# A change to a kernel

A Trainium2 kernel in raw Bass. Each change is traced through the code before it is run; then its result is given, and at the end why.

## The inputs

From the reference program:

~~~python
D_MODEL = 1024
BATCH = 1
SEQ = 512
DEPTH = 2
N_MIXERS = 4
DN_ALPHA = (2.0 * DEPTH) ** 0.25
DN_BETA = (8.0 * DEPTH) ** -0.25
LN_EPS = 1e-5
GDN_HEADS = 8
GDN_DK = D_MODEL // GDN_HEADS
GDN_DV = D_MODEL // GDN_HEADS
GDN_CONV = 4
GDN_CHUNK = 64
RET_HEADS = 4
RET_DK = D_MODEL // RET_HEADS
RET_DV = 2 * D_MODEL // RET_HEADS
RET_CHUNK = 128
RET_ROPE_BASE = 10000.0
GMLP_CHUNK = 128
GMLP_WIDTH = 2 * D_MODEL
GMLP_GROUPS = 8
SB_HEADS = 16
SB_DH = D_MODEL // SB_HEADS
SB_BLOCK = 128
FFN_HIDDEN = ((8 * D_MODEL // 3 + 255) // 256) * 256
FFN_CONV = 3
F32 = jnp.float32
DEPTH_2 = 1
HG_HEADS = 4
HG_HD = 128
HG_WIDTH = HG_HEADS * HG_HD
HG_CHUNK = 64
NSA_HEADS = 8
NSA_KV_HEADS = 2
NSA_HD = 64
NSA_GROUP = NSA_HEADS // NSA_KV_HEADS
NSA_WIDTH = NSA_HEADS * NSA_HD
NSA_KV_WIDTH = NSA_KV_HEADS * NSA_HD
N_BRANCH = 3
CMP_BLOCK = 32
CMP_STRIDE = 16
CMP_HIDDEN = 256
SLC_BLOCK = 64
SLC_TOPK = 16
SLC_Q_CHUNK = 64
WIN = 512
WIN_Q_BLOCK = 128
ROPE_DIM = NSA_HD // 4
def setup_inputs(seed=0):
    out = dict(first_inputs(seed))
    for name, value in second_inputs(seed + 1).items():
        if name != "x":
            out[name + "_2"] = value
    return out
def setup_inputs(seed=0):
    import zlib
    import numpy as np
    out = dict(_drawn_inputs(seed))
    spreads = {}
    factors = {'cond_b': 8.0,
     'ada_b': 4.429,
     'ffn_conv_b': 8.0,
     'gdn_norm_w': 8.0,
     'norm1_g_2': 6.833,
     'hg_norm_g_2': 22.073,
     'q_norm_g_2': 93.804,
     'k_norm_g_2': 30.593,
     'pe_cmp_2': 200.0,
     'norm2_g_2': 20.198,
     'conv_b_2': 20.775}
    for name, (base, spread) in spreads.items():
        noise = np.random.default_rng([zlib.crc32(name.encode()), seed]).standard_normal(out[name].shape)
        drawn = base * np.exp(spread * noise) if base else spread * noise
        out[name] = __import__('jax').numpy.asarray(drawn.astype(out[name].dtype))
    for name, factor in factors.items():
        out[name] = (out[name] * factor).astype(out[name].dtype)
    return out
~~~

## The kernel

This version passes the check below. Parts that the changes do not touch are left out, as marked.

~~~python
from contextlib import ExitStack
import numpy as np
import concourse.bass as bass
from concourse import mybir
ACT = mybir.ActivationFunctionType
ALU = mybir.AluOpType
F32 = mybir.dt.float32
I32 = mybir.dt.int32
AX = mybir.AxisListType.X
P = 128
D = 1024
T = 512
KC = D // P
NT = T // P
TH = T // 2
# ... lines 16 to 19 left out
FC = FF // P
GH = 8
RH, RDK, RDV = 4, 256, 512
# ... lines 23 to 28 left out
SLOTS = 3
SLOT = 4096
# ... lines 31 to 34 left out
    def tick(self, *name):
        self.n += 1
        if name:
            self.plan[(self.engine, *name)] = self.n
        return 1
    def mark(self, *name):
        self.plan[(self.engine, *name)] = self.n
# ... lines 42 to 72 left out
def program(nc, dr, out, plan):
    loads = load_order()
    load_at = {key: n for n, key in enumerate(loads)}
    with ExitStack() as ctx:
# ... lines 77 to 80 left out
        B = [ctx.enter_context(nc.psum_tensor(f"bank{i}", [P, 512], F32)) for i in range(8)]
        B4 = [b[:, :].rearrange("p (i c) -> p i c", c=P) for b in B]
        pe_done, act_done, dve_done, pool_done = (sem(n) for n in ("pe_done", "act_done", "dve_done", "pool_done"))
        ring_full = [sem(f"ring_full{s}") for s in range(SLOTS)]
# ... lines 85 to 92 left out
        PE, AC, DV, PO = (Steps(plan, e) for e in ("pe", "act", "dve", "pool"))
        DONE = {"pe": pe_done, "act": act_done, "dve": dve_done, "pool": pool_done}
        def at(*name):
            return plan.get(name, 1)
        ring = sb("ring", [P, SLOTS, SLOT])
        XT = sb("XT", [P, KC, T])
        HT = sb("HT", [P, KC, T])
        arena = sb("arena", [P, 26000])
# ... lines 101 to 107 left out
        mod1 = sb("mod1", [P, 3, 48])
# ... lines 109 to 115 left out
        wab = sb("wab", [P, KC, 64])
# ... lines 117 to 119 left out
        def region(offset, *shape):
            size = int(np.prod(shape))
            v = arena[:, offset:offset + size]
            if len(shape) == 2:
                v = v.rearrange("p (a b) -> p a b", b=shape[1])
            if len(shape) == 3:
                v = v.rearrange("p (a b c) -> p a b c", b=shape[1], c=shape[2])
            return v
# ... lines 128 to 131 left out
        def begin(eng, me, stage):
            n = stages.index(stage) if stage in stages else (stages.append(stage) or len(stages) - 1)
            if n and eng is not None:
                for other, steps in (("pe", PE), ("act", AC), ("dve", DV), ("pool", PO)):
                    v = plan.get((other, "end", stages[n - 1]), 0)
                    if v:
                        eng.wait_ge(DONE[other], v)
        def slot_of(pe, key):
            n = load_at[key]
            pe.wait_ge(ring_full[n % SLOTS], 16 * (n // SLOTS + 1))
            return ring[:, n % SLOTS, :]
# ... lines 143 to 146 left out
        def used(key):
            PE.mark("used", load_at[key])
# ... lines 149 to 206 left out
        squares = [region(19456 + n * T, T) for n in range(2)]
        rstd = region(18944, T)
        mean2 = region(18432, T)
        x_sum, sq_sum = mean2, rstd
        def pe_residual(pe, tag, key_of, kc, src, per_load, has_mean, has_squares=True):
            begin(pe, "pe", tag)
            for n in range(KC):
                w = units(pe, key_of(n // per_load), kc)
                bank = B[n % 2]
                if n >= 2:
                    pe.wait_ge(dve_done, at("dve", tag, "res", n - 2))
                for k in range(kc):
                    last = nc.tensor.matmul(bank[:, :], w[:, n % per_load, k, :], src(k), start=(k == 0), stop=(k == kc - 1))
                last.then_inc(pe_done, PE.tick(tag, "proj", n))
                if n % per_load == per_load - 1:
                    used(key_of(n // per_load))
            pe_sums(pe, tag, KC - 1, has_mean, has_squares)
        def pe_sums(pe, tag, last_chunk, has_mean, has_squares):
            if has_mean:
                pe.wait_ge(dve_done, at("dve", tag, "x_sum", KC - 2))
                nc.tensor.matmul(B[2][:, :], ones[:, 1, :], x_sum, start=True, stop=False)
            if has_squares:
                pe.wait_ge(dve_done, at("dve", tag, "sq_sum", KC - 2))
                nc.tensor.matmul(B[3][:, :], ones[:, 1, :], sq_sum, start=True, stop=False)
            if has_mean:
                pe.wait_ge(dve_done, at("dve", tag, "res", last_chunk))
                nc.tensor.matmul(B[2][:, :], ones[:, 1, :], XT[:, last_chunk, :], start=False, stop=True)
            if has_squares:
                pe.wait_ge(act_done, at("act", tag, "square", KC - 1))
                nc.tensor.matmul(B[3][:, :], ones[:, 1, :], squares[(KC - 1) % 2], start=False, stop=True)\
                    .then_inc(pe_done, PE.tick(tag, "sums", KC - 1))
            PE.mark("end", tag)
        def act_residual(act, tag):
            begin(act, "act", tag)
            for n in range(KC):
                act.wait_ge(dve_done, at("dve", tag, "res", n))
                if n >= 2:
                    act.wait_ge(dve_done, at("dve", tag, "sq_sum", max(n - 2, 1)))
                nc.scalar.activation(squares[n % 2], XT[:, n, :], ACT.Square).then_inc(act_done, AC.tick(tag, "square", n))
            AC.mark("end", tag)
# ... lines 247 to 255 left out
        def pe_up(pe, i):
# ... lines 257 to 268 left out
            def m1(j):
                A11, A12, A21, A22, Bg, Bx = operands(j)
# ... lines 271 to 273 left out
            def m2(j):
                A11, A12, A21, A22, Bg, Bx = operands(j)
                pe.wait_ge(act_done, at("act", tag, "m1", j))
                product(j, "M2", Bg[:, 0:TH], A12, HT[:, 4:8, 0:TH], False, 4 if j == 0 else None)
            def m7(j):
                A11, A12, A21, A22, Bg, Bx = operands(j)
# ... lines 280 to 285 left out
            def rest(j):
                A11, A12, A21, A22, Bg, Bx = operands(j)
                S1, S2, S4 = up_S[j % 2]
                pe.wait_ge(dve_done, at("dve", tag, "S1", j))
                product(j, "M5", Bg[:, TH:T], S1, up_T[0], True)
                pe.wait_ge(act_done, at("act", tag, "m7", j))
                if j == 0:
                    pe.wait_ge(dve_done, at("dve", tag, "T4"))
                product(j, "M4", Bx[:, 0:TH], A22, up_T[3], False)
                if j >= 2:
                    pe.wait_ge(dve_done, at("dve", tag, "U2", j - 2))
                pe.wait_ge(dve_done, at("dve", tag, "S4", j))
                product(j, "M6", Bx[:, TH:T], S2, up_T[1], True)
                pe.wait_ge(dve_done, at("dve", tag, "t", j))
                product(j, "M3", Bg[:, TH:T], S4, HT[:, 4:8, TH:T], False)
# ... lines 301 to 316 left out
        def pe_down(pe, i, has_mean, has_squares=True):
# ... lines 318 to 326 left out
            for p in range(KC // 2):
                wa, wb = (slot_of(pe, ("down", i, 2 * p + n))[:, 0:FC * P].rearrange("p (k n) -> p k n", n=P) for n in range(2))
                Bg, Bx = B[p % 2], B[4 + p % 2]
# ... lines 330 to 366 left out
        def act_down(act, i, has_squares=True):
            tag = f"down{i}"
            begin(None, None, tag)
            def square(m):
                act.wait_ge(dve_done, at("dve", tag, "res", ORDER[m]))
                if m >= 2:
                    act.wait_ge(dve_done, at("dve", tag, "sq_sum", max(m - 2, 1)))
                nc.scalar.activation(squares[m % 2], XT[:, ORDER[m], :], ACT.Square).then_inc(act_done, AC.tick(tag, "square", m))
# ... lines 375 to 390 left out
        def down_weights(dve, i, p):
            tag = f"down{i}"
            wa, wb = (ring[:, load_at[("down", i, 2 * p + n)] % SLOTS, 0:FC * P].rearrange("p (k n) -> p k n", n=P) for n in range(2))
            A11, A12, A21, A22 = wa[:, 0:KH2, :], wa[:, KH2:FC, :], wb[:, 0:KH2, :], wb[:, KH2:FC, :]
            def first():
# ... lines 396 to 398 left out
                nc.vector.tensor_tensor(dn_S1, A21, A22, ALU.add).then_inc(dve_done, DV.tick(tag, "S1", p))
                nc.vector.tensor_tensor(A21, A11, A21, ALU.subtract).then_inc(dve_done, DV.tick(tag, "S3", p))
# ... lines 401 to 404 left out
                nc.vector.tensor_tensor(dn_S2, dn_S1, A11, ALU.subtract).then_inc(dve_done, DV.tick(tag, "S2", p))
# ... lines 406 to 409 left out
                nc.vector.tensor_tensor(dn_S4, A12, dn_S2, ALU.subtract).then_inc(dve_done, DV.tick(tag, "S4", p))
# ... lines 411 to 413 left out
        def dve_down(dve, i, gate, mi, has_mean, has_squares=True):
            tag = f"down{i}"
            g = mod1 if mi < 2 else mod
            n_sum = [0]
            def add(n, half, src, gated, name=None):
                cols = (slice(0, TH), slice(TH, T), slice(0, T))[half]
                x = XT[:, n, cols]
                if half == 2:
                    x = x.rearrange("p (a t) -> p a t", a=2)
                ins = nc.vector.scalar_tensor_tensor(out=x, in0=src, scalar=g[:, mi, gate + n:gate + n + 1], in1=x, op0=ALU.mult, op1=ALU.add)
                ins.then_inc(dve_done, DV.tick(tag, *name) if name else DV.tick())
            def taken(n):
                m = n_sum[0]
                n_sum[0] += 1
                if has_mean and 0 < m < KC - 1:
                    dve.wait_ge(dve_done, DV.n)
                    nc.vector.tensor_tensor(x_sum, XT[:, ORDER[0], :] if m == 1 else x_sum, XT[:, n, :], ALU.add)\
                        .then_inc(dve_done, DV.tick(tag, "x_sum", m))
            for p in range(KC // 2):
                Bg, Bx, a, b = B[p % 2], B[4 + p % 2], 2 * p, 2 * p + 1
# ... lines 434 to 461 left out
                nc.vector.tensor_tensor(up_U2, B[6][:, 0:TH], up_m1[0], ALU.add).then_inc(dve_done, DV.tick(tag, "U2", p))
# ... lines 463 to 470 left out
                dve.wait_ge(pe_done, at("pe", tag, "M3", p))
# ... lines 472 to 484 left out
        ORDER = (1, 0, 3, 2, 5, 4, 7, 6)
# ... lines 486 to 488 left out
        dn_T2 = region(13312, KH2, TH)
        dn_S1, dn_S2, dn_S4 = region(16128, KH2, P), region(21504, KH2, P), region(21504 + KH2 * P, KH2, P)
# ... lines 491 to 497 stand in the diff
                        part()
                dve.wait_ge(pe_done, at("pe", tag, "proj", n))
                nc.vector.scalar_tensor_tensor(out=XT[:, n, :], in0=B[n % 2][:, :], scalar=g[:, i, gate + n:gate + n + 1],
                                               in1=XT[:, n, :], op0=ALU.mult, op1=ALU.add)\
                    .then_inc(dve_done, DV.tick(tag, "res", n))
                if has_mean and 0 < n < KC - 1:
                    dve.wait_ge(dve_done, DV.n)
                    nc.vector.tensor_tensor(x_sum, XT[:, 0, :] if n == 1 else x_sum, XT[:, n, :], ALU.add)\
                        .then_inc(dve_done, DV.tick(tag, "x_sum", n))
                if has_squares:
                    dve_square_sum(dve, tag, n)
            DV.mark("end", tag)
        def dve_square_sum(dve, tag, n):
            if 0 < n < KC - 1:
                dve.wait_ge(act_done, at("act", tag, "square", n))
                if n > 1:
                    dve.wait_ge(dve_done, at("dve", tag, "sq_sum", n - 1))
                nc.vector.tensor_tensor(sq_sum, squares[0] if n == 1 else sq_sum, squares[n % 2], ALU.add)\
                    .then_inc(dve_done, DV.tick(tag, "sq_sum", n))
        def dve_combine(dve, which, i, sc, sh, scaled):
            g, b, m1 = lnp[:, which, :, 0], lnp[:, which, :, 1], mod1[:, i, sc:sc + KC]
            nc.vector.tensor_tensor(comb_v[:, 0, :], g, m1, ALU.mult).then_inc(dve_done, DV.tick())
# ... lines 520 to 604 left out
        def dve_weights(dve, i, j):
            tag = f"up{i}"
            n = load_at[("up", i, j // 2)]
            w = ring[:, n % SLOTS, :].rearrange("p (u k n) -> p u k n", u=4, k=KC)
            u = 2 * (j % 2)
            A11, A12, A21, A22 = w[:, u, 0:4, :], w[:, u, 4:8, :], w[:, u + 1, 0:4, :], w[:, u + 1, 4:8, :]
            S1, S2, S4 = up_S[j % 2]
            def first():
                dve.wait_ge(ring_full[n % SLOTS], 16 * (n // SLOTS + 1))
                if j >= 2:
                    dve.wait_ge(pe_done, at("pe", tag, "M3", j - 2))
                nc.vector.tensor_tensor(S1, A21, A22, ALU.add).then_inc(dve_done, DV.tick(tag, "S1", j))
                nc.vector.tensor_tensor(A21, A11, A21, ALU.subtract).then_inc(dve_done, DV.tick(tag, "S3", j))
            def second():
                dve.wait_ge(dve_done, at("dve", tag, "S1", j))
                nc.vector.tensor_tensor(S2, S1, A11, ALU.subtract).then_inc(dve_done, DV.tick(tag, "S2", j))
                dve.wait_ge(dve_done, at("dve", tag, "S2", j))
                nc.vector.tensor_tensor(S4, A12, S2, ALU.subtract).then_inc(dve_done, DV.tick(tag, "S4", j))
            return first, second
# ... lines 624 to 627 left out
                nc.vector.tensor_tensor(dn_T1, HR[:, 0:KH2, :], HL[:, 0:KH2, :], ALU.subtract).then_inc(dve_done, DV.tick(tag, "T1"))
# ... lines 629 to 631 left out
                    nc.vector.tensor_tensor(HR[:, k, :], HR[:, KH2:FC, :][:, k, :], HR[:, k, :], ALU.subtract).then_inc(dve_done, DV.tick(tag, "T3", n))
            else:
                dve.wait_ge(dve_done, at("dve", tag, "T1"))
                nc.vector.tensor_tensor(dn_T2, HR[:, KH2:FC, :], dn_T1, ALU.subtract).then_inc(dve_done, DV.tick(tag, "T2"))
                dve.wait_ge(dve_done, at("dve", tag, "T2"))
                nc.vector.tensor_tensor(dn_T4a, HL[:, KH2:KH2 + 5, :], dn_T2[:, 0:5, :], ALU.subtract).then_inc(dve_done, DV.tick())
                nc.vector.tensor_tensor(dn_T4b, HL[:, KH2 + 5:FC, :], dn_T2[:, 5:KH2, :], ALU.subtract).then_inc(dve_done, DV.tick(tag, "T4"))
        def dve_up(dve, i):
# ... lines 640 to 643 left out
            nc.vector.tensor_tensor(up_T[0], HR[:, 0:4, :], HL[:, 0:4, :], ALU.subtract).then_inc(dve_done, DV.tick(tag, "T1"))
            dve.wait_ge(act_done, at("act", norm, "modulated", 7))
            nc.vector.tensor_tensor(up_T[2], HR[:, 4:8, :], HR[:, 0:4, :], ALU.subtract).then_inc(dve_done, DV.tick(tag, "T3"))
            dve.wait_ge(dve_done, at("dve", tag, "T1"))
            nc.vector.tensor_tensor(up_T[1], HR[:, 4:8, :], up_T[0], ALU.subtract).then_inc(dve_done, DV.tick(tag, "T2"))
            dve.wait_ge(dve_done, at("dve", tag, "T2"))
            nc.vector.tensor_tensor(up_T[3], HL[:, 4:8, :], up_T[1], ALU.subtract).then_inc(dve_done, DV.tick(tag, "T4"))
            def finish_sums(j):
                Bg, Bx, u = B[j % 2], B[2 + j % 2], ffn_u[:, j % 2, :]
# ... lines 653 to 677 left out
            for j in range(FC + 1):
                if j < FC:
                    Bg, Bx = B[j % 2], B[2 + j % 2]
                    first, second = dve_weights(dve, i, min(j + 1, FC - 1))
# ... lines 682 to 708 left out
                    nc.vector.tensor_tensor(up_U2, Bx[:, TH:T], up_m1[j % 2], ALU.add).then_inc(dve_done, DV.tick(tag, "U2", j))
# ... lines 710 to 941 left out
        def act_gdn(act):
# ... lines 943 to 982 left out
            def square(h, u):
                act.wait_ge(act_done, at("act", "gdn", "silu", h, u))
                if h:
                    act.wait_ge(pe_done, at("pe", "gdn", "sums", h - 1, u))
                nc.scalar.activation(G[("s1", "s2")[u]], G[("qs", "ks")[u]], ACT.Square).then_inc(act_done, AC.tick("gdn", "sq", h, u))
# ... lines 988 to 998 left out
            def gate(h):
# ... lines 1000 to 1057 left out
        def dve_conv4(dve, h, u, j0=0, j1=4):
            out_, src = G[("cq", "ck", "cv")[u]], B[u % 2]
# ... lines 1060 to 1073 left out
        def dve_gdn(dve):
# ... lines 1075 to 1148 left out
            def gated(h):
                dve.wait_ge(act_done, at("act", "gdn", "oc", h))
                nc.vector.tensor_tensor(OT_g[:, h, :], OT_g[:, h, :], G["zs"], ALU.mult).then_inc(dve_done, DV.tick("gdn", "gated", h))
# ... lines 1152 to 1238 left out
        OT_r = region(0, 16, T)
        o = 16 * T
        R = {}
# ... lines 1242 to 1244 left out
        ret_G = region(o, 4, T); o += 4 * T
# ... lines 1246 to 1252 left out
        ret_m1 = [sel[:, 2 * a:2 * a + 2, :].rearrange("p i c -> p (i c)") for a in range(2)]
        ret_m7 = [sel[:, 4 + 2 * a:6 + 2 * a, :].rearrange("p i c -> p (i c)") for a in range(2)]
        def ret_banks(kind, h):
            return 4 - 4 * (h % 2) if kind == "qk" else 4 * (h % 2)
        def ret_places(kind, h, a):
            Z = ret_banks(kind, h)
            if kind == "v":
                lo, hi = B[Z + a], B[Z + 2 + a]
                return lo[:, 0:TH], lo[:, TH:T], hi[:, 0:TH], hi[:, TH:T]
            row, next_row = B[Z + 2 * a], B[Z + 2 * a + 1]
            return row[:, 0:TH], next_row[:, 0:TH], row[:, TH:T], next_row[:, TH:T]
        def ret_part(kind, h, a):
            n = load_at[("ret_" + kind, h)]
            slot = ring[:, n % SLOTS, :]
            if kind == "v":
                w = slot.rearrange("p (k n) -> p k n", k=KC)
                lo, hi = slice(2 * a, 2 * a + 2), slice(4 + 2 * a, 6 + 2 * a)
# ... lines 1270 to 1275 stand in the diff
                pe.wait_ge(dve_done, at("dve", "ret", "o_sum", h))
                nc.tensor.matmul(B[4 - 4 * (h % 2)][:, :], ones[:, 2, :], ret_ss, start=True, stop=True).then_inc(pe_done, PE.tick("ret", "mean", h))
            def variance(h):
                pe.wait_ge(dve_done, at("dve", "ret", "sq_sum", h))
                nc.tensor.matmul(B[5 - 4 * (h % 2)][:, :], ones[:, 2, :], ret_ss, start=True, stop=True)\
                    .then_inc(pe_done, PE.tick("ret", "var", h))
            def product(kind, h, a, name, out_, A, X, cols, first, fresh=True, inputs=None):
                for k in range(4):
                    if inputs is not None:
                        wait_input(pe, "norm1", inputs + k)
                    flag = first and fresh and k == 0
# ... lines 1287 to 1292 left out
            def products(kind, h):
# ... lines 1294 to 1335 left out
                for a in range(2):
                    pe.wait_ge(dve_done, at("dve", "ret", "S4", kind, h, 1 if kind == "v" else a))
                    pe.wait_ge(dve_done, at("dve", "ret", "U2" if kind == "v" else "t", kind, h, a))
# ... lines 1339 to 1341 left out
            for h in range(RH):
# ... lines 1343 to 1345 left out
                for j in range(NT):
                    for c, (kk, qq) in enumerate((("k1", "q1"), ("k2", "q2"))):
                        last = nc.tensor.matmul(B[X + j][:, 0:T - j * P], R[kk][:, j * P:(j + 1) * P], R[qq][:, j * P:T],
# ... lines 1349 to 1356 left out
                        last = nc.tensor.matmul(B[X + c][:, j * P:T], ret_V[:, j, c * P:(c + 1) * P], ret_P[:, j, 0:T - j * P],
                                                start=(j == 0), stop=(j == NT - 1))
                    last.then_inc(pe_done, PE.tick("ret", "o", h, c))
# ... lines 1360 to 1367 stand in the diff
            def third_sums(kind, h):
                n = load_at[("ret_" + kind, h)]
                dve.wait_ge(ring_full[n % SLOTS], 16 * (n // SLOTS + 1))
                for a in range(2):
                    A11, A12, A21, A22 = ret_part(kind, h, a)
                    nc.vector.tensor_tensor(A21, A11, A21, ALU.subtract).then_inc(dve_done, DV.tick("ret", "S3", kind, h, a))
            def other_sums(kind, h):
                for a in range(2):
                    A11, A12, A21, A22 = ret_part(kind, h, a)
                    dve.wait_ge(dve_done, at("dve", "ret", "S3", kind, h, a))
                    dve.wait_ge(pe_done, at("pe", "ret", "M7", kind, h, 1 if kind == "v" else a))
                    nc.vector.tensor_tensor(A21, A22, A21, ALU.subtract).then_inc(dve_done, DV.tick("ret", "S2", kind, h, a))
                for a in range(2):
                    A11, A12, A21, A22 = ret_part(kind, h, a)
                    dve.wait_ge(dve_done, at("dve", "ret", "S2", kind, h, a))
                    nc.vector.tensor_tensor(A11, A11, A21, ALU.add).then_inc(dve_done, DV.tick("ret", "S1", kind, h, a))
                for a in range(2):
                    A11, A12, A21, A22 = ret_part(kind, h, a)
                    nc.vector.tensor_tensor(A12, A12, A21, ALU.subtract).then_inc(dve_done, DV.tick("ret", "S4", kind, h, a))
            def partial(kind, h):
                for a in range(2):
                    dve.wait_ge(pe_done, at("pe", "ret", "M5", kind, h, a))
                    dve.wait_ge(act_done, at("act", "ret", "m7", kind, h, a))
                    nc.vector.tensor_tensor(ret_m7[a], ret_places(kind, h, a)[2], ret_m7[a], ALU.add)\
                        .then_inc(dve_done, DV.tick("ret", "t", kind, h, a))
            def quarters(kind, h):
                for a in range(2):
                    c11, c21, c12, c22 = ret_places(kind, h, a)
# ... lines 1396 to 1398 left out
                    nc.vector.tensor_tensor(ret_m1[a], c22, ret_m1[a], ALU.add).then_inc(dve_done, DV.tick("ret", "U2", kind, h, a))
# ... lines 1400 to 1420 left out
            def centred(h):
# ... lines 1422 to 1426 left out
                for c in range(1, 4):
                    dve.wait_ge(act_done, at("act", "ret", "sq", h, c))
                    dve.wait_ge(dve_done, DV.n)
                    nc.vector.tensor_tensor(ret_ss, R["sq0"] if c == 1 else ret_ss, R[f"sq{c % 2}"], ALU.add)\
                        .then_inc(dve_done, DV.tick("ret", "sq_sum", h))
                    DV.mark("ret", "sq_taken", h, c)
            def scaled(h):
                dve.wait_ge(act_done, at("act", "ret", "std", h))
                for c in range(4):
                    nc.vector.tensor_tensor(OT_r[:, 4 * h + c, :], OT_r[:, 4 * h + c, :], R["rs"], ALU.mult).then_inc(dve_done, DV.tick())
            def gated(h):
                dve.wait_ge(dve_done, DV.n)
                for c in range(4):
                    last = nc.vector.tensor_tensor(OT_r[:, 4 * h + c, :], OT_r[:, 4 * h + c, :], ret_G[:, c, :], ALU.mult)
                last.then_inc(dve_done, DV.tick("ret", "out", h))
            third_sums("qk", 0)
            dve.wait_ge(act_done, at("act", "norm1", "modulated", 7))
            nc.vector.tensor_tensor(ret_T[2], HR[:, 4:8, :], HR[:, 0:4, :], ALU.subtract).then_inc(dve_done, DV.tick("ret", "T3"))
            nc.vector.tensor_tensor(ret_T[0], HR[:, 0:4, :], HL[:, 0:4, :], ALU.subtract).then_inc(dve_done, DV.tick("ret", "T1"))
            dve.wait_ge(dve_done, at("dve", "ret", "T1"))
# ... lines 1447 to 1460 stand in the diff
                    scaled(h - 1)
                partial("v", h)
                third_sums("g", h)
                if h:
                    gated(h - 1)
# ... lines 1466 to 1473 left out
                other_sums("g", h)
                partial("g", h)
# ... lines 1476 to 1493 stand in the diff
            for h in range(RH):
                for n, a, b in ((0, "q1", "q2"), (2, "k1", "k2")):
# ... lines 1496 to 1498 left out
                    nc.gpsimd.tensor_tensor(R[a], R["ta"], R["tc"], ALU.subtract)
                    nc.gpsimd.tensor_tensor(R[b], R["tb"], R["td"], ALU.add)\
# ... lines 1501 to 1507 stand in the diff
                for a in range(2):
                    act.wait_ge(pe_done, at("pe", "ret", name, kind, h, a))
                    if before is not None:
                        act.wait_ge(dve_done, at("dve", "ret", "c", *before, a))
                    src, dst = (ret_places(kind, h, a)[0], ret_m1[a]) if name == "M1" else (ret_places(kind, h, a)[1], ret_m7[a])
                    nc.scalar.activation(dst, src, ACT.Copy).then_inc(act_done, AC.tick("ret", name.lower(), kind, h, a))
            def squares_of(h):
                for c in range(4):
# ... lines 1516 to 1518 left out
                    nc.scalar.activation(R[f"sq{c % 2}"], OT_r[:, 4 * h + c, :], ACT.Square).then_inc(act_done, AC.tick("ret", "sq", h, c))
            def root(h):
                act.wait_ge(pe_done, at("pe", "ret", "var", h))
                act_rsqrt(act, R["rs"], B[5 - 4 * (h % 2)][:, :], 5).then_inc(act_done, AC.tick("ret", "std", h))
            keep("M1", "qk", 0, None)
            keep("M7", "qk", 0, None)
            for h in range(RH):
# ... lines 1526 to 1531 left out
                for a in range(2):
                    act.wait_ge(pe_done, at("pe", "ret", "M2", "v", h, a))
                    nc.scalar.activation(ret_V[:, a, 0:TH], B[Y + a][:, 0:TH], ACT.Copy).then_inc(act_done, AC.tick("ret", "v", h, a))
                keep("M7", "v", h, ("qk", h))
                keep("M1", "g", h, ("v", h))
                keep("M7", "g", h, ("v", h))
                for u in range(4):
# ... lines 1539 to 1541 left out
                    nc.scalar.activation(ret_G[:, u, :], B[Y + u][:, :], ACT.Silu).then_inc(act_done, AC.tick("ret", "gate", h, u))
                for c in range(4):
                    act.wait_ge(pe_done, at("pe", "ret", "o", h, c))
# ... lines 1545 to 1553 stand in the diff
        QH = region(o, HH, T); o += HH * T
        KH = region(o, HH, T); o += HH * T
        BH = region(o, HH, T); o += HH * T
# ... lines 1557 to 1568 left out
        AHEAD = 3 * KC
        HG_SLOTS = 18
        FILL_TO = [96, 132, 168, KC * len(UNITS)]
        def fill_to(h, s):
            first = FILL_TO[h - 1] if h else AHEAD
# ... lines 1574 to 1728 left out
        def dve_hg(dve):
# ... lines 1730 to 1737 left out
            for h in range(HH):
                q, k = QH[:, h, :], KH[:, h, :]
                def diff(h, t):
# ... lines 1741 to 1751 left out
                    elif kind == "level":
                        s = LEVELS[x]
                        lo, up = halves(b, x)
# ... lines 1755 to 1897 left out
        def half(g):
# ... lines 1899 to 2137 left out
        def _(pe):
# ... lines 2139 to 2161 left out
            pe_residual(pe, "gdn_out", lambda l: ("gdn_out", l), KC, lambda k: OT_g[:, k, :], 4, True)
            begin(None, None, "norm0"); PE.mark("end", "norm0")
            pe_up(pe, 0)
# ... lines 2165 to 2171 stand in the diff
            begin(None, None, "norm3"); PE.mark("end", "norm3")
            begin(None, None, "norm4")
            pe_squares(pe, "norm4")
            pe_hg(pe)
            pe_nsa(pe)
            pe_residual(pe, "mix_out", lambda l: ("mix_out", l), KC, lambda k: GH_[:, k, :] if k < HH else HT[:, k, :], 4, False)
            begin(None, None, "norm5"); PE.mark("end", "norm5")
# ... lines 2179 to 2181 left out
        def _(sp):
            for n, key in enumerate(loads):
                if n == SLOTS:
                    for l in range(1, 4):
                        sp.dma_start(first_ada[l - 1], dr["w"]["ada"][0][l]).then_inc(first_ada_in[l - 1], 16)
                    sp.dma_start(XT[:, :, :], dr["xT"]).then_inc(x_in, 16)
                if n >= SLOTS and (loads[n - SLOTS][0] == "ada" or loads[n - SLOTS] == ("cond", 1)):
                    sp.wait_ge(dve_done, at("dve", "used", n - SLOTS))
                elif n >= SLOTS:
                    sp.wait_ge(pe_done, at("pe", "used", n - SLOTS))
                    if loads[n - SLOTS][0] == "down":
                        sp.wait_ge(dve_done, at("dve", "used", n - SLOTS))
                src = dr["w"][key[0]]
                for x in key[1:]:
                    src = src[x]
                sp.dma_start(ring[:, n % SLOTS, 0:src.shape[-1]], src).then_inc(ring_full[n % SLOTS], 16)
        @block.scalar
        def _(act):
# ... lines 2200 to 2206 left out
            for name, dst in (("wab", wab), ("gvec", gvec), ("sel", sel[0:GH]), ("gconv", gconv), ("ident", ident), ("causal", causal),
# ... lines 2208 to 2212 left out
            act_residual(act, "gdn_out")
            act_layer_norm(act, "norm0", "gdn_out", True)
            act_up(act, 0)
# ... lines 2216 to 2222 stand in the diff
            act_layer_norm(act, "norm3", "down1", False)
            act_rms(act, "norm4", "norm4")
            nc.scalar.activation(small[:, 4:8], lbl[:, 0, :], ACT.Exp).then_inc(act_done, AC.tick())
# ... lines 2226 to 2228 left out
            act_residual(act, "mix_out")
            act_rms(act, "norm5", "mix_out")
            act_up(act, 2)
            act_down(act, 2, False)
            for n in ORDER:
                act.wait_ge(dve_done, at("dve", "down2", "res", n))
                act.dma_start(out[:, n, :], XT[:, n, :]).then_inc(stored, 16)
            act.wait_ge(stored, 16 * KC)
        @block.vector
        def _(dve):
            dve.wait_ge(vectors_in, 16 * N_VECTORS)
            n = load_at[("cond", 1)]
            dve.wait_ge(ring_full[n % SLOTS], 16 * (n // SLOTS + 1))
# ... lines 2242 to 2258 left out
            nc.vector.tensor_tensor(lbl[:, 0, :], lbl[:, 0, :], small[:, 48:52], ALU.subtract).then_inc(dve_done, DV.tick())
            nc.vector.tensor_tensor(lbl[:, 1, :], lbl[:, 1, :], small[:, 48:52], ALU.subtract).then_inc(dve_done, DV.tick())
            dve_residual(dve, "gdn_out", 16, 0, True)
            dve_layer_norm(dve, "norm0", "gdn_out", 0, 0, 32, 24, True)
            dve_up(dve, 0)
# ... lines 2264 to 2270 stand in the diff
            dve_layer_norm(dve, "norm3", "down1", 3, 2, 8, 0, False)
            dve_rms(dve, "norm4", 4, 8, 0, True)
            dve_hg(dve)
            dve_nsa(dve)
            dve_residual(dve, "mix_out", 16, 2, False)
# ... lines 2276 to 2323 left out
    last = np.arange(NCMP) * CS + CB - 1
# ... lines 2325 to 2346 left out
def cols(v):
    return v.reshape(-1, P).T
def layout(x):
# ... lines 2350 to 2365 left out
    for half in range(2):
# ... lines 2367 to 2395 left out
    ups = [x["ffn_up"][0], x["ffn_up"][1], x["w_up_2"][0]]
# ... lines 2397 to 2404 left out
    hq, hf, hi, hg, nq = (w[:, 512 * n:512 * (n + 1)] for n in range(5))
# ... lines 2406 to 2434 left out
~~~

## The check

Each version is built for the chip and then run in the instruction-level simulator with its race detector on. The run must end, and the outputs must be finite and agree with the reference within bounds. A version can fail by a data race, a semaphore race, a deadlock, NaN or inf, wrong values, a read of memory that it has not written, or a refusal by the build. The simulator fills memory that was never written with NaN and refuses most reads of bytes that still belong to an earlier tile. The race detector takes semaphore waits and drains, with what follows from them, as order. Queue order serves between TensorE's matmuls and transposes, except in the row-tile case below; on another engine it does not order a compute instruction's write after an earlier compute instruction's read, whatever the distance. It also counts as data races, when nothing orders them, two engines on one PSUM bank and 32-partition quadrant, reads included; two matmuls from different row tiles of one tiling mode into one bank and quadrant; and two Pool instructions in which different Q7 cores both read or both write the same 16 partitions, the cores being counted from each operand's start partition. A wait on an engine's compute instruction covers its earlier compute instructions. Most reads of SBUF or PSUM bytes last written under another tensor's name are refused, padding included.

## Change 1, to the kernel above

~~~diff
--- before.py
+++ after.py
@@ -491,7 +491,7 @@
         def dve_residual(dve, tag, gate, i, has_mean, has_squares=True):
             begin(dve, "dve", tag)
             g = mod1 if i < 2 else mod
-            ups = {"gdn_out": 0, "ret_out": 1, "mix_out": 2}
+            ups = {"gdn_out": 0, "mix_out": 2}
             for n in range(KC):
                 if n == KC - 1 and tag in ups:
                     for part in dve_weights(dve, ups[tag], 0):
@@ -1270,6 +1270,212 @@
                 return w[:, lo, 0:TH], w[:, hi, 0:TH], w[:, lo, TH:T], w[:, hi, TH:T]
             w = slot.rearrange("p (u k n) -> p u k n", u=4, k=KC)
             return w[:, 2 * a, 0:4, :], w[:, 2 * a, 4:8, :], w[:, 2 * a + 1, 0:4, :], w[:, 2 * a + 1, 4:8, :]
+        out_T1, out_T3, out_T2, out_T4 = (region(n, 8, TH) for n in (21504, 23552, 10240, 13824))
+        out_S1 = [region(8192 + 1024 * n, 8, P) for n in range(2)]
+        out_m1 = ret_m1 + ret_m7
+        out_m7 = [wab[:, 4 * n:4 * n + 4, :].rearrange("p k c -> p (k c)") for n in range(2)]
+        out_banks = [(B[4], B[7]), (B[5], B[0]), (B[6], B[1]), (B[4], B[7])]
+        def out_quarters(p):
+            n = load_at[("ret_out", p)]
+            w = ring[:, n % SLOTS, :].rearrange("p (u k n) -> p u k n", u=2, k=16)
+            return w[:, 0, 0:8, :], w[:, 0, 8:16, :], w[:, 1, 0:8, :], w[:, 1, 8:16, :]
+        def pe_out(pe, p, name, fresh=True):
+            A11, A12, A21, A22 = out_quarters(p)
+            Bg, Bx = out_banks[p]
+            if name == "M1":
+                slot_of(pe, ("ret_out", p))
+                if p < 3:
+                    pe.wait_ge(act_done, at("act", "ret", "gate", RH - 1, 3))
+                else:
+                    pe.wait_ge(dve_done, at("dve", "ret_out", "res", 0))
+                out_, w, x, first = Bg[:, 0:TH], A11, OT_r[:, 0:8, 0:TH], True
+            elif name == "M5":
+                pe.wait_ge(dve_done, at("dve", "ret_out", "T1"))
+                pe.wait_ge(dve_done, at("dve", "ret_out", "S1", p))
+                pe.wait_ge(act_done, at("act", "ret_out", "m1", p))
+                if p >= 2:
+                    pe.wait_ge(dve_done, at("dve", "ret_out", "c11", p))
+                out_, w, x, first = Bg[:, TH:T], out_S1[p % 2], out_T1, True
+            elif name == "M2":
+                pe.wait_ge(act_done, at("act", "ret_out", "m1", p))
+                out_, w, x, first = Bg[:, 0:TH], A12, OT_r[:, 8:16, 0:TH], False
+            elif name == "M7":
+                pe.wait_ge(dve_done, at("dve", "ret_out", "T3", 1))
+                pe.wait_ge(dve_done, at("dve", "ret_out", "S3", p))
+                if p == 3:
+                    pe.wait_ge(dve_done, at("dve", "ret_out", "res", 0))
+                out_, w, x, first = Bx[:, 0:TH], A21, out_T3, True
+            elif name == "M4":
+                pe.wait_ge(dve_done, at("dve", "ret_out", "T4", 1))
+                pe.wait_ge(act_done, at("act", "ret_out", "m7", p))
+                out_, w, x, first = Bx[:, 0:TH], A22, out_T4, False
+            elif name == "M6":
+                pe.wait_ge(dve_done, at("dve", "ret_out", "T2", 1))
+                pe.wait_ge(dve_done, at("dve", "ret_out", "S2", p))
+                out_, w, x, first = Bx[:, TH:T], A11, out_T2, True
+            else:
+                pe.wait_ge(dve_done, at("dve", "ret_out", "S4", p))
+                pe.wait_ge(dve_done, at("dve", "ret_out", "t", p))
+                out_, w, x, first = Bg[:, TH:T], A12, OT_r[:, 8:16, TH:T], False
+            for k in range(8):
+                if name == "M2" and p == 0 and k >= 4:
+                    pe.wait_ge(dve_done, at("dve", "ret", "out", RH - 1, k - 4))
+                last = nc.tensor.matmul(out_, w[:, k, :], x[:, k, :], start=(first and fresh and k == 0), stop=(k == 7),
+                                        skip_group_check=not (first and fresh))
+            last.then_inc(pe_done, PE.tick("ret_out", name, p))
+            if name == "M3":
+                used(("ret_out", p))
+        def pe_ret_out(pe):
+            begin(None, None, "ret_out")
+            for p in range(3):
+                pe_out(pe, p, "M2")
+            for name in ("M7", "M4", "M6", "M3"):
+                pe_out(pe, 0, name)
+            for name in ("M7", "M4", "M6", "M3"):
+                pe_out(pe, 1, name)
+            for name in ("M5", "M7", "M4", "M6"):
+                pe_out(pe, 2, name)
+            pe_out(pe, 3, "M1")
+            pe_out(pe, 2, "M3")
+            for name in ("M2", "M5", "M7", "M4", "M6", "M3"):
+                pe_out(pe, 3, name)
+            pe_sums(pe, "ret_out", ORDER[-1], True, True)
+        def act_keep_out(act, name, p):
+            act.wait_ge(pe_done, at("pe", "ret_out", name, p))
+            if name == "M1":
+                if p == 0:
+                    act.wait_ge(dve_done, at("dve", "ret", "c", "g", RH - 1, 1))
+                nc.scalar.activation(out_m1[p], out_banks[p][0][:, 0:TH], ACT.Copy).then_inc(act_done, AC.tick("ret_out", "m1", p))
+            else:
+                if p >= 2:
+                    act.wait_ge(dve_done, at("dve", "ret_out", "bt", p - 2))
+                nc.scalar.activation(out_m7[p % 2], out_banks[p][1][:, 0:TH], ACT.Copy).then_inc(act_done, AC.tick("ret_out", "m7", p))
+        def act_ret_out(act):
+            begin(None, None, "ret_out")
+            def square(m):
+                act.wait_ge(dve_done, at("dve", "ret_out", "res", ORDER[m]))
+                if m >= 2:
+                    act.wait_ge(dve_done, at("dve", "ret_out", "sq_sum", max(m - 2, 1)))
+                nc.scalar.activation(squares[m % 2], XT[:, ORDER[m], :], ACT.Square).then_inc(act_done, AC.tick("ret_out", "square", m))
+            for p in range(4):
+                if p:
+                    square(2 * p - 2)
+                    square(2 * p - 1)
+                act_keep_out(act, "M7", p)
+                if p == 2:
+                    act_keep_out(act, "M1", 3)
+            square(KC - 2)
+            square(KC - 1)
+            AC.mark("end", "ret_out")
+        def out_first(dve, p):
+            A11, A12, A21, A22 = out_quarters(p)
+            n = load_at[("ret_out", p)]
+            dve.wait_ge(ring_full[n % SLOTS], 16 * (n // SLOTS + 1))
+            if p >= 2:
+                dve.wait_ge(pe_done, at("pe", "ret_out", "M5", p - 2))
+            nc.vector.tensor_tensor(out_S1[p % 2], A21, A22, ALU.add).then_inc(dve_done, DV.tick("ret_out", "S1", p))
+        def out_third(dve, p):
+            A11, A12, A21, A22 = out_quarters(p)
+            nc.vector.tensor_tensor(A21, A11, A21, ALU.subtract).then_inc(dve_done, DV.tick("ret_out", "S3", p))
+        def out_second(dve, p):
+            A11, A12, A21, A22 = out_quarters(p)
+            dve.wait_ge(pe_done, at("pe", "ret_out", "M1", p))
+            dve.wait_ge(dve_done, at("dve", "ret_out", "S3", p))
+            nc.vector.tensor_tensor(A11, out_S1[p % 2], A11, ALU.subtract).then_inc(dve_done, DV.tick("ret_out", "S2", p))
+        def out_fourth(dve, p):
+            A11, A12, A21, A22 = out_quarters(p)
+            dve.wait_ge(pe_done, at("pe", "ret_out", "M2", p))
+            dve.wait_ge(dve_done, at("dve", "ret_out", "S2", p))
+            nc.vector.tensor_tensor(A12, A12, A11, ALU.subtract).then_inc(dve_done, DV.tick("ret_out", "S4", p))
+        def out_tokens(dve, name, part):
+            lo, hi = slice(4 * part, 4 * part + 4), slice(8 + 4 * part, 12 + 4 * part)
+            L, R_ = OT_r[:, :, 0:TH], OT_r[:, :, TH:T]
+            if name == "T3":
+                nc.vector.tensor_tensor(out_T3[:, lo, :], R_[:, hi, :], R_[:, lo, :], ALU.subtract).then_inc(dve_done, DV.tick("ret_out", "T3", part))
+            elif name == "T2":
+                nc.vector.tensor_tensor(out_T2[:, lo, :], R_[:, hi, :], out_T1[:, lo, :], ALU.subtract)\
+                    .then_inc(dve_done, DV.tick("ret_out", "T2", part))
+            else:
+                dve.wait_ge(dve_done, at("dve", "ret_out", "T2", part))
+                nc.vector.tensor_tensor(out_T4[:, lo, :], L[:, hi, :], out_T2[:, lo, :], ALU.subtract)\
+                    .then_inc(dve_done, DV.tick("ret_out", "T4", part))
+        def dve_ret_out(dve):
+            tag = "ret_out"
+            begin(None, None, tag)
+            n_sum = [0]
+            def add(n, half, src, name=None):
+                cols = (slice(0, TH), slice(TH, T), slice(0, T))[half]
+                x = XT[:, n, cols]
+                if half == 2:
+                    x = x.rearrange("p (a t) -> p a t", a=2)
+                nc.vector.scalar_tensor_tensor(out=x, in0=src, scalar=mod1[:, 1, 16 + n:17 + n], in1=x, op0=ALU.mult, op1=ALU.add)\
+                    .then_inc(dve_done, DV.tick(tag, *name) if name else DV.tick())
+            def taken(n):
+                m = n_sum[0]
+                n_sum[0] += 1
+                if 0 < m < KC - 1:
+                    dve.wait_ge(dve_done, DV.n)
+                    nc.vector.tensor_tensor(x_sum, XT[:, ORDER[0], :] if m == 1 else x_sum, XT[:, n, :], ALU.add)\
+                        .then_inc(dve_done, DV.tick(tag, "x_sum", m))
+            def c11(p):
+                dve.wait_ge(pe_done, at("pe", tag, "M2", p))
+                add(2 * p, 0, out_banks[p][0][:, 0:TH], ("c11", p))
+            def partial(p):
+                dve.wait_ge(pe_done, at("pe", tag, "M5", p))
+                dve.wait_ge(act_done, at("act", tag, "m7", p))
+                nc.vector.tensor_tensor(out_m7[p % 2], out_banks[p][0][:, TH:T], out_m7[p % 2], ALU.add).then_inc(dve_done, DV.tick(tag, "t", p))
+                dve.wait_ge(dve_done, DV.n)
+                add(2 * p + 1, 1, out_m7[p % 2], ("bt", p))
+            def rest(p):
+                Bg, Bx = out_banks[p]
+                a, b, U2 = 2 * p, 2 * p + 1, out_m1[p]
+                dve.wait_ge(pe_done, at("pe", tag, "M6", p))
+                dve.wait_ge(act_done, at("act", tag, "m1", p))
+                nc.vector.tensor_tensor(U2, Bx[:, TH:T], U2, ALU.add).then_inc(dve_done, DV.tick(tag, "U2", p))
+                add(b, 0, Bx[:, 0:TH])
+                dve.wait_ge(dve_done, DV.n)
+                add(b, 2, U2.rearrange("p (a t) -> p a t", a=1).to_broadcast([P, 2, TH]), ("res", b))
+                add(a, 1, U2)
+                taken(b)
+                dve.wait_ge(pe_done, at("pe", tag, "M3", p))
+                dve.wait_ge(dve_done, DV.n)
+                add(a, 1, Bg[:, TH:T], ("res", a))
+                taken(a)
+            out_tokens(dve, "T3", 1)
+            out_tokens(dve, "T2", 1)
+            out_tokens(dve, "T4", 1)
+            out_first(dve, 2)
+            out_third(dve, 2)
+            c11(0)
+            out_fourth(dve, 0)
+            out_second(dve, 2)
+            c11(1)
+            out_fourth(dve, 1)
+            c11(2)
+            out_fourth(dve, 2)
+            partial(0)
+            rest(0)
+            dve_square_sum(dve, tag, 0)
+            dve_square_sum(dve, tag, 1)
+            partial(1)
+            rest(1)
+            dve_square_sum(dve, tag, 2)
+            dve_square_sum(dve, tag, 3)
+            out_first(dve, 3)
+            out_third(dve, 3)
+            partial(2)
+            out_second(dve, 3)
+            rest(2)
+            c11(3)
+            out_fourth(dve, 3)
+            dve_square_sum(dve, tag, 4)
+            dve_square_sum(dve, tag, 5)
+            partial(3)
+            for part in dve_weights(dve, 1, 0):
+                part()
+            rest(3)
+            dve_square_sum(dve, tag, 6)
+            DV.mark("end", tag)
         def pe_ret(pe):
             begin(None, None, "ret")
             def mean(h):
@@ -1360,8 +1566,13 @@
                 if h + 1 < RH:
                     pe.wait_ge(act_done, at("act", "ret", "gate", h, 3))
                     products("qk", h + 1)
+            pe_out(pe, 0, "M1")
             mean(RH - 1)
+            pe_out(pe, 1, "M1")
+            pe_out(pe, 2, "M1")
             variance(RH - 1)
+            pe_out(pe, 0, "M5", False)
+            pe_out(pe, 1, "M5", False)
             PE.mark("end", "ret")
         def dve_ret(dve):
             HL, HR = HT[:, :, 0:TH], HT[:, :, TH:T]
@@ -1447,14 +1658,14 @@
             nc.vector.tensor_tensor(ret_T[1], HR[:, 4:8, :], ret_T[0], ALU.subtract).then_inc(dve_done, DV.tick("ret", "T2"))
             dve.wait_ge(dve_done, at("dve", "ret", "T2"))
             nc.vector.tensor_tensor(ret_T[3], HL[:, 4:8, :], ret_T[1], ALU.subtract).then_inc(dve_done, DV.tick("ret", "T4"))
-            begin(dve, "dve", "ret")
+            begin(None, None, "ret")
             dve.wait_ge(ret_tables_in, 32)
             other_sums("qk", 0)
+            third_sums("v", 0)
             partial("qk", 0)
             quarters("qk", 0)
             for h in range(RH):
                 X = 4 - 4 * (h % 2)
-                third_sums("v", h)
                 rope(h)
                 other_sums("v", h)
                 if h:
@@ -1476,18 +1687,38 @@
                 if h + 1 < RH:
                     third_sums("qk", h + 1)
                 quarters("g", h)
+                if h == RH - 1:
+                    out_first(dve, 0)
+                    nc.vector.tensor_tensor(out_T1, OT_r[:, 0:8, TH:T], OT_r[:, 0:8, 0:TH], ALU.subtract).then_inc(dve_done, DV.tick("ret_out", "T1"))
+                    out_third(dve, 0)
+                    out_first(dve, 1)
                 for c in range(1, 4):
                     dve.wait_ge(act_done, at("act", "ret", "o", h, c))
                     dve.wait_ge(dve_done, DV.n)
                     nc.vector.tensor_tensor(ret_ss, OT_r[:, 4 * h, :] if c == 1 else ret_ss, OT_r[:, 4 * h + c, :], ALU.add)\
                         .then_inc(dve_done, DV.tick("ret", "o_sum", h))
+                if h == RH - 1:
+                    out_third(dve, 1)
+                    out_tokens(dve, "T3", 0)
+                    dve.wait_ge(dve_done, at("dve", "ret_out", "T1"))
+                    out_tokens(dve, "T2", 0)
                 centred(h)
                 if h + 1 < RH:
                     other_sums("qk", h + 1)
+                    third_sums("v", h + 1)
                     partial("qk", h + 1)
                     quarters("qk", h + 1)
-            scaled(RH - 1)
-            gated(RH - 1)
+            dve.wait_ge(dve_done, DV.n)
+            for c in range(4):
+                nc.vector.tensor_tensor(OT_r[:, 4 * RH - 4 + c, :], OT_r[:, 4 * RH - 4 + c, :], ret_G[:, c, :], ALU.mult).then_inc(dve_done, DV.tick())
+            out_second(dve, 0)
+            out_second(dve, 1)
+            out_tokens(dve, "T4", 0)
+            dve.wait_ge(act_done, at("act", "ret", "std", RH - 1))
+            for c in range(4):
+                nc.vector.tensor_tensor(OT_r[:, 4 * RH - 4 + c, :], OT_r[:, 4 * RH - 4 + c, :], R["rs"], ALU.mult)\
+                    .then_inc(dve_done, DV.tick("ret", "out", RH - 1, c))
+            dve.wait_ge(dve_done, DV.n)
             DV.mark("end", "ret")
         def pool_ret(pool):
             begin(pool, "pool", "ret")
@@ -1501,7 +1732,7 @@
                         .then_inc(pool_done, PO.tick("ret", "ropeq" if n == 0 else "rope", h))
             PO.mark("end", "ret")
         def act_ret(act):
-            begin(act, "act", "ret")
+            begin(None, None, "ret")
             act.dma_start(ret_cos, dr["ret_cos"]).then_inc(ret_tables_in, 16)
             act.dma_start(ret_sin, dr["ret_sin"]).then_inc(ret_tables_in, 16)
             def keep(name, kind, h, before):
@@ -1545,9 +1776,14 @@
                     nc.scalar.activation(OT_r[:, 4 * h + c, :], B[X + c][:, :], ACT.Copy).then_inc(act_done, AC.tick("ret", "o", h, c))
                 if h + 1 < RH:
                     keep("M1", "qk", h + 1, ("g", h))
+                else:
+                    act_keep_out(act, "M1", 0)
                 squares_of(h)
                 if h + 1 < RH:
                     keep("M7", "qk", h + 1, ("g", h))
+                else:
+                    act_keep_out(act, "M1", 1)
+                    act_keep_out(act, "M1", 2)
                 root(h)
             AC.mark("end", "ret")
         o = 0
@@ -2165,7 +2401,7 @@
             pe_down(pe, 0, True)
             begin(None, None, "norm1"); PE.mark("end", "norm1")
             pe_ret(pe)
-            pe_residual(pe, "ret_out", lambda l: ("ret_out", l), 16, lambda k: OT_r[:, k, :], 2, True)
+            pe_ret_out(pe)
             begin(None, None, "norm2"); PE.mark("end", "norm2")
             pe_up(pe, 1)
             pe_down(pe, 1, True)
@@ -2216,7 +2452,7 @@
             act_down(act, 0)
             act_layer_norm(act, "norm1", "down0", True)
             act_ret(act)
-            act_residual(act, "ret_out")
+            act_ret_out(act)
             act_layer_norm(act, "norm2", "ret_out", True)
             act_up(act, 1)
             act_down(act, 1)
@@ -2264,7 +2500,7 @@
             dve_down(dve, 0, 40, 0, True)
             dve_layer_norm(dve, "norm1", "down0", 1, 1, 8, 0, True)
             dve_ret(dve)
-            dve_residual(dve, "ret_out", 16, 1, True)
+            dve_ret_out(dve)
             dve_layer_norm(dve, "norm2", "ret_out", 2, 1, 32, 24, True)
             dve_up(dve, 1)
             dve_down(dve, 1, 40, 1, True)
~~~

### Trace

1. Hunks in order.
 - `ups` loses `ret_out`.
 - New helpers: `out_T1..T4`, `out_S1`, `out_m1` (in `sel`), `out_m7` (in `wab`), `out_banks`, `pe_out`, `pe_ret_out`, `act_keep_out`, `act_ret_out`, the `out_*` weight and token sums, `dve_ret_out`.
 - `pe_ret` tail: M1 for p=0..2 around `mean` and `variance`, then M5 for p=0,1.
 - `dve_ret`: `begin` without waits, `third_sums("v")` moved earlier, early output sums in head 3, and a new tail that gates first and scales second.
 - `act_ret`: `begin` without waits, `act_keep_out` calls in head 3.
 - The three engine bodies call the new functions.

2. Banks. Head 3 has its gate products in B4..B7 and its outputs in B0..B3. M1(0) goes to B4 after `at("act","ret","gate",3,3)`, so B4..B7 have been read. `mean(3)` uses B[4-4]=B0 and `variance(3)` uses B1. M7(1) writes B0 and M7(2) writes B1. Both wait on `T3` part 1, which DVE issues after `centred` and after its wait on act `std`. The readers of B0 and B1 are therefore finished.

3. Accumulation bits, where a start clears the whole bank's bits (Trainium skill, PSUM page). For p=0: M1 starts B4[0:256]; M5 with `fresh=False` finds clear bits and overwrites B4[256:512]; M2 adds to the left half; M3 adds to the right half. For p=2: M1, M2, then M5 with a start; the left half is already complete and M3 needs only the right-half bits. Bx: M7 starts, M4 adds, M6 starts the right half when the left is finished. The products come out right.

4. Bank collisions. M5(p≥2) waits `c11`. For p<2, M5 comes before M2, and `c11` waits M2. M3(p) waits `S4`, issued after `c11(p)`, and waits `t`, the last read of Bg before M3. M4 waits act `m7`. M1(3) into B4 and M7(3) into B7 wait `res` 0, which ends `rest(0)`. No pair remains open.

5. Deadlock? The load of ret_out 3 needs `used` of ret_out 0, from M3(0). M3(0) needs `S4`(0) and `t`(0), and DVE issues both before `out_first(3)`. Act at p=2 does squares 2 and 3, M7(2), then M1(3); M1(3) is issued by PE before M3(2) and needs only `res` 0. `out_second(3)` waits M1(3), which PE reaches after M6(2), and `S2`(2) is already issued. At p=3, squares 4 and 5 need `rest(2)`, which DVE finishes before `partial(3)`. The up(1,0) load needs M3(1). No cycle.

6. Weight sums. `out_third` overwrites A21 after `out_first` read it on the same queue, with no wait. `dve_weights` does the identical S1 then S3 on adjacent lines and is in the passing kernel, so this pattern alone does not decide. `out_second` waits M1 and `S3` before replacing A11; `out_fourth` waits M2 and `S2`. `out_S1[0]` is rewritten for p=2 after M5(0), and its DVE reader S2(0) is covered by the closing `dve.wait_ge(dve_done, DV.n)` of `dve_ret`.

7. `out_m1[0..2]` are `ret_m1[0]`, `ret_m1[1]`, `ret_m7[0]`. Act waits `at("dve","ret","c","g",3,1)` before the first, covering the rest. `out_m7` is a 256-column part of `wab`; `bt` p-2 guards reuse. M2(0) with k≥4 waits `out` k-4, matching OT_r[12..15]. Sums use squares alternately: square(2) waits `sq_sum` 1, square(7) waits `sq_sum` 5. These counts agree.

8. Arena places: T1 21504..23552, T3 ..25600, S1 8192..10240, T2 10240..12288, T4 13824..15872. Offsets of most `R` names, `ret_V` and the tables are left out, so aliases cannot be settled. The same holds for the destination of the cosine and sine DMAs after the removed `begin` waits.

9. `rest(p)`: U2 is written, then `dve.wait_ge(dve_done, DV.n)` precedes its reads by `add(b,2)` and `add(a,1)`. The second `add(a,1)` has another `DV.n` wait. `partial` also waits before reading `out_m7`. These same-engine read-after-writes are closed.

10. New tail of `dve_ret`. After `dve.wait_ge(dve_done, DV.n)`, four instructions write OT_r[12+c] = OT_r[12+c] * ret_G[c]. Then S2(0), S2(1), T4(0), and four instructions read OT_r[12+c] to multiply by `R["rs"]`. Does a wait between them cover the gating writes?
 - `out_second(0)` and `(1)` wait PE M1(0) and M1(1), and DVE `S3`(0) and `S3`(1), all without dependence on the gating.
 - `out_tokens("T4",0)` waits `T2` part 0, issued before `centred`.
 - `at("act","ret","std",3)` follows PE `var`, which waits `sq_sum` of head 3, again before the gating. The M1(1) and M1(2) ahead of `var` wait only on ring loads and act gates.
 Every value waited for is at or below DVE's count before the first gating tick. Gating c=0 and scaling c=0 lie seven DVE instructions apart, with nothing ordering them. The removed `gated` had exactly this wait, `dve.wait_ge(dve_done, DV.n)`, between the two multiplications.

11. Does distance close it? The Trainium skill's VectorE page says the DRAIN does not make a same-engine read-after-write safe; one intervening op removed it in a measurement, so silicon would probably be right here. The check counts waits and drains as order, and between compute instructions queue order only for TensorE's matmuls and transposes, except in the row-tile case. The surrounding code waits even at long distance, as in `S3` before `S2`.

12. Forecast. Products, banks and waits across engines trace clean. The unclosed access is the scaling of OT_r[12..15] reading and rewriting what the gating wrote on VectorE without a covering wait, on every schedule. A data race is the expected first failure; the remaining doubt is whether seven instructions of distance are accepted.

Verdict before the run: it fails with a data race (chance of passing: 42 in 100).

### Result

The version failed with a data race.

~~~text
RaceCondition: Single-core race (core 0)
READ(arena) without proper synchronization with prior op WRITE(arena) which is DVE instruction #1419, but this READ is only synchronized with DVE instructions through #1418.
Prior Instruction I-14680 : DVE TensorTensor wait:S[dve_done]>=1322 out=[dt.float32@arena_set+6144:[[26000, 128], [1, 512]]] in=[dt.float32@arena_set+6144:[[26000, 128], [1, 512]], dt.float32@arena_set+15872:[[26000, 128], [1, 512]]] op=AluOpType.mult  update:S[dve_done]++1
Current Instruction I-14693 : DVE TensorTensor wait:S[act_done]>=436 out=[dt.float32@arena_set+6144:[[26000, 128], [1, 512]]] in=[dt.float32@arena_set+6144:[[26000, 128], [1, 512]], dt.float32@arena_set+13312:[[26000, 128], [1, 512]]] op=AluOpType.mult  update:S[dve_done]++1
~~~

## Trying a fix

Step 10 found this fault. Offset 6144 is `OT_r[12]`, 15872 `ret_G[0]`, 13312 `R["rs"]`. I-14680 (its wait: `dve_done` 1322) is the first gating, DVE #1419; I-14693 its scaling, whose `act_done` 436 wait orders only through #1418. One DVE wait before scaling covers all four pairs.

~~~diff
--- before.py
+++ after.py
@@ -1716,4 +1716,5 @@
             out_tokens(dve, "T4", 0)
             dve.wait_ge(act_done, at("act", "ret", "std", RH - 1))
+            dve.wait_ge(dve_done, DV.n)
             for c in range(4):
                 nc.vector.tensor_tensor(OT_r[:, 4 * RH - 4 + c, :], OT_r[:, 4 * RH - 4 + c, :], R["rs"], ALU.mult)\
~~~

At the added line `DV.n` counts the four gating ticks, both `S2` and `T4`, all already issued, so the wait cannot deadlock and orders every scaling after its gating. It adds no tick, so the planned counts stay. The remaining risk is a fault hidden behind this one: `dve_ret_out` was not reached on DVE, and the regions of `up_S` and of several tables are left out. Its printed waits and banks trace clean, so a pass is likely. Chance of passing: 77 in 100.

The patched version passed the check.

The run confirms that the added wait removes the reported race and that the simulator finds nothing behind it; the patched version was not run on a chip. The patch cures the fault but over-orders: `DV.n` also counts both `S2` ticks and `T4`, which the scaling does not read. A wait on the fourth gating's own tick would be enough for the four pairs.

## Why change 1 failed

The deciding rule is the check's: waits and drains count as order, and between compute instructions queue order serves only TensorE's matmuls and transposes, except in the row-tile case, so a VectorE read after a VectorE write needs a drain or a wait that covers the write, directly or through what follows from other waits. Before the change, the wait that opens `gated` stood between the two multiplications. The Trainium skill's VectorE page reports stale same-engine reads, removed by one intervening DVE op. Six stand here, so harm on a chip is unlikely.

The trace in hindsight. The forecast was right, and step 10 decided it; its seven instructions of distance recount correctly. One clause of step 5 is too narrow: M1(3) does not need only `res` 0, since `slot_of` also makes it wait for the load of ret_out 3, which step 5 itself traces back to M3(0); its conclusion of no cycle stands. Step 6 says that `out_third` follows `out_first` with no wait; that is false for p=1, where the `dve.wait_ge(dve_done, DV.n)` of the `o_sum` loop stands between them and covers `S1`(1). Step 4 says that `res` 0 ends `rest(0)`; it is the last bank read there, but `taken(0)` still issues an `x_sum` after it, which changes nothing for the banks. Step 11's doubt, whether distance is accepted, is settled for the checker: it is not. The patched version keeps the `S1` then `S3` order of step 6, the bank plan of steps 2 to 4 and the slot order of step 5, so none of them fails the check. Steps 2 and 7 lean partly on left-out lines, for the gate banks and the `c` ticks. Step 8 left aliasing open; the pass settles it for the simulator only.

To carry over. When a VectorE operation reads what an earlier VectorE operation wrote, and the two are reordered or split by other work, check that a drain or a wait between them covers the earlier write, directly or through other waits; neither instructions in between nor waits on work issued before that write count as order for this check.
